# A change to a kernel

A Trainium2 kernel in Tile. Each change is traced through the code before it is run; then its result is given, and at the end why.

## The inputs

From the reference program:

~~~python
D_MODEL = 2048
BATCH = 1
SEQ = 256
DEPTH = 2
N_MIXERS = 2
N_LAYERS_A = (DEPTH + N_MIXERS - 1) // N_MIXERS
N_LAYERS_B = DEPTH // N_MIXERS
CHUNK = 64
EPS = 1e-6
A_HEADS = 8
A_DV = D_MODEL // A_HEADS
A_DK = A_DV // 2
A_QK = A_HEADS * A_DK
A_V = A_HEADS * A_DV
A_IN = 2 * A_QK + 2 * A_V + 4 * A_HEADS
B_EXPAND = 128
B_HEADS = D_MODEL // B_EXPAND
B_DK = B_EXPAND
B_DV = D_MODEL // B_HEADS
B_F = B_HEADS * B_DK
B_V = B_HEADS * B_DV
B_IN = 3 * B_F + 2 * B_V
D_FF = 5504
CONV_W = 3
kernel_name = "hybrid_mlstm_hgrn2_convglu_encoder"
_drawn_inputs = setup_inputs
def setup_inputs(seed: int = 0) -> dict:
    key = jax.random.key(seed)
    ks = jax.random.split(key, 20)
    f32 = jnp.float32
    nrm = lambda k, shape, scale: jax.random.normal(k, shape, f32) * scale
    i_bias = -3.0 + 0.1 * jax.random.normal(ks[0], (N_LAYERS_A, 2, A_HEADS), f32)
    f_bias = jnp.linspace(3.0, 6.0, A_HEADS, dtype=f32) + 0.1 * jax.random.normal(ks[1], (N_LAYERS_A, 2, A_HEADS), f32)
    b_gate = jnp.stack([i_bias[:, 0], f_bias[:, 0], i_bias[:, 1], f_bias[:, 1]], axis=1).reshape(N_LAYERS_A, 4 * A_HEADS)
    return {
        "x": jax.random.normal(ks[2], (BATCH, SEQ, D_MODEL), f32),
        "norm_mix_g": 1.0 + nrm(ks[3], (DEPTH, D_MODEL), 0.02),
        "norm_ffn_g": 1.0 + nrm(ks[4], (DEPTH, D_MODEL), 0.02),
        "mlstm_w_in": nrm(ks[5], (N_LAYERS_A, D_MODEL, A_IN), D_MODEL ** -0.5),
        "mlstm_b_gate": b_gate,
        "mlstm_head_g": 1.0 + nrm(ks[6], (N_LAYERS_A, A_V), 0.02),
        "mlstm_w_out": nrm(ks[7], (N_LAYERS_A, A_V, D_MODEL), A_V ** -0.5),
        "hgrn_w_in": nrm(ks[8], (N_LAYERS_B, D_MODEL, B_IN), D_MODEL ** -0.5),
        "hgrn_lb": nrm(ks[9], (DEPTH, B_F), 0.5),
        "hgrn_head_g": 1.0 + nrm(ks[10], (N_LAYERS_B, B_V), 0.02),
        "hgrn_w_out": nrm(ks[11], (N_LAYERS_B, B_V, D_MODEL), B_V ** -0.5),
        "ffn_w_up": nrm(ks[12], (DEPTH, D_MODEL, 2 * D_FF), D_MODEL ** -0.5),
        "ffn_conv_w": nrm(ks[13], (DEPTH, CONV_W, D_FF), CONV_W ** -0.5),
        "ffn_conv_b": nrm(ks[14], (DEPTH, D_FF), 0.02),
        "ffn_w_down": nrm(ks[15], (DEPTH, D_FF, D_MODEL), D_FF ** -0.5),
        "final_g": 1.0 + nrm(ks[16], (D_MODEL,), 0.02),
    }
def setup_inputs(seed=0):
    import zlib
    import numpy as np
    out = dict(_drawn_inputs(seed))
    spreads = {}
    factors = {'mlstm_head_g': 3.77,
     'hgrn_head_g': 21.318,
     'ffn_conv_b': 3.556,
     'final_g': 8.444,
     'norm_ffn_g': 3.522}
    for name, (base, spread) in spreads.items():
        noise = np.random.default_rng([zlib.crc32(name.encode()), seed]).standard_normal(out[name].shape)
        drawn = base * np.exp(spread * noise) if base else spread * noise
        out[name] = __import__('jax').numpy.asarray(drawn.astype(out[name].dtype))
    for name, factor in factors.items():
        out[name] = (out[name] * factor).astype(out[name].dtype)
    return out
~~~

## The kernel

This version passes the check below.

~~~python
from contextlib import ExitStack
import numpy as np
import concourse.bass as bass
import concourse.tile as tile
from concourse import mybir
F32 = mybir.dt.float32
F32R = mybir.dt.float32r
I32 = mybir.dt.int32
AF = mybir.ActivationFunctionType
ALU = mybir.AluOpType
PSUM = bass.MemoryType.PSUM
P = 128
T = 256
D = 2048
KT = D // P
FT = 5504 // P
FA = 22
FB = FT - FA
AH = 8
BH = 16
EPS = 1e-6
QSCALE = 128 ** -0.5
BIG = 1.0e4
NEG = -3.0e38
_COLS = [
    ("mix_g", 2 * KT), ("ffn_g", 2 * KT), ("a_head_g", KT), ("b_head_g", KT), ("final_g", KT),
    ("lb", 2 * KT), ("b_gate", 1), ("conv_b", 2 * FT), ("conv_w", 2 * 3 * FT),
]
OFF, _n = {}, 0
for _name, _w in _COLS:
    OFF[_name] = _n
    _n += _w
NPP = _n
STEP = 1.9
SPREAD = 2.4
LOOK = 3
RAW = 3
WB = 4
MIX = 4
FIRST = (0, 1, 2, 4, 7, 10, 13, 16)
LEVELS = (1, 2, 4, 8, 16, 32, 64)
C_ID, C_MF, C_MB, C_LV = 0, 128, 384, 640
NCST = C_LV + len(LEVELS) * P
def trunk_kernel(ctx, tc, xT, pp_d, cst_d, w_first, w_aq, w_ak, w_av, w_ao, w_aout,
                 w_bq, w_bv, w_bg, w_bout, w_up, w_down, out, mscr, stop=9):
    nc = tc.nc
    act, dve, pool, pe = nc.scalar, nc.vector, nc.gpsimd, nc.tensor
    keep = ctx.enter_context(tc.tile_pool(name="keep", bufs=1))
    wpool = ctx.enter_context(tc.tile_pool(name="wpool", bufs=1))
    ev = ctx.enter_context(tc.tile_pool(name="ev", bufs=1))
    psm = ctx.enter_context(tc.tile_pool(name="psm", bufs=4, space=PSUM))
    psa = ctx.enter_context(tc.tile_pool(name="psa", bufs=4, space=PSUM))
    pp = keep.tile([P, NPP], F32, name="pp")
    cst = keep.tile([P, NCST], F32, name="cst")
    ones = keep.tile([P, T], F32, name="ones")
    pad = keep.tile([P, 8], F32, name="pad")
    hmx = keep.tile([P, 2], F32, name="mhalf")
    hx = keep.tile([P, KT, T], F32, name="hx")
    hT = [hx[:, k] for k in range(KT)]
    ident = cst[:, C_ID:C_ID + P]
    def col(name, i):
        o = OFF[name] + i
        return pp[:, o:o + 1]
    def aux(name):
        return psa.tile([P, 512], F32, tag="aux", name=name)
    class Side:
        def __init__(self):
            self.now, self.jobs = 0.0, []
        def push(self, gen):
            self.jobs.append([gen, self.now])
        def step(self, job):
            try:
                job[1] = self.now + (next(job[0]) or STEP)
            except StopIteration:
                self.jobs.remove(job)
        def tick(self, dt):
            self.now += dt
            for job in list(self.jobs):
                if job[1] <= self.now:
                    self.step(job)
        def until(self, ready):
            while not ready():
                assert self.jobs
                for job in list(self.jobs):
                    self.step(job)
        def drain(self):
            self.until(lambda: not self.jobs)
    side = Side()
    class Chunk:
        def __init__(self, kind, src, nk, x, done, before=None, last=False):
            self.last = last
            self.kind, self.src, self.nk, self.x, self.done, self.before = kind, src, nk, x, done, before
            self.width = {"fm": 256, "tm": 512, "first": 512 + P}[kind]
    def split_weights(chunks):
        first = True
        for ch in chunks:
            total = ch.nk * ch.width
            cuts = [0]
            if ch.last and total % 1024:
                cuts.append(total % 1024)
            if first:
                cuts = [k * ch.width for k in FIRST]
            while cuts[-1] < total:
                cuts.append(min(total, cuts[-1] + 2048))
            step = ch.width if first else 1024
            for b0, b1 in zip(cuts, cuts[1:]):
                n = b1 - b0
                raw = wpool.tile([P, 2048], F32, tag="raw", bufs=RAW, name="raw")
                nc.sync.dma_start(raw[:, :n], ch.src[:, b0:b0 + n])
                if first:
                    k0, k1 = b0 // ch.width, b1 // ch.width
                    (nc.scalar if k0 < 2 else nc.sync).dma_start(hx[:, k0:k1], xT[:, k0:k1])
                    if k0 == 0:
                        nc.scalar.dma_start(pp[:, 0:KT], pp_d[:, 0:KT])
                for c0 in range(0, n, step):
                    m = min(step, n - c0)
                    wh = wpool.tile([P, 1024], F32R, tag="wh", bufs=WB, name="wh")
                    wl = wpool.tile([P, 1024], F32R, tag="wl", bufs=WB, name="wl")
                    r = raw[:, c0:c0 + m]
                    act.copy(wh[:, :m], r)
                    dve.tensor_tensor(wl[:, :m], r, wh[:, :m].bitcast(F32), ALU.subtract)
                    yield wh, wl, m // ch.width
            first = False
    def stream(chunks):
        pieces = split_weights(chunks)
        ready = []
        def fetch():
            p = next(pieces, None)
            if p is not None:
                ready.append(p)
        for _ in range(LOOK):
            fetch()
        for ch in chunks:
            if ch.before:
                ch.before()
            ps = [psm.tile([P, 512], F32, tag="mm", name="mm") for _ in range(3 if ch.kind == "first" else 2)]
            k = 0
            while k < ch.nk:
                fetch()
                wh, wl, n = ready.pop(0)
                if ch.last:
                    for f in range(2):
                        for kk in range(n):
                            x, c = ch.x(k + kk), kk * 256 + f * P
                            terms = ((wh, 0), (wl, 0), (wh, T))
                            for i, (w, o) in enumerate(terms):
                                pe.matmul(ps[f][:, 0:T], w[:, c:c + P], x[:, o:o + T], start=(k + kk == 0 and i == 0),
                                          stop=(k + kk == ch.nk - 1 and i == 2))
                    k += n
                    continue
                for kk in range(n):
                    x = ch.x(k)
                    st, sp = k == 0, k == ch.nk - 1
                    if ch.kind != "fm":
                        c = slice(kk * 512, (kk + 1) * 512)
                        for t in range(2):
                            xh, xl = x[:, t * P:(t + 1) * P], x[:, T + t * P:T + (t + 1) * P]
                            pe.matmul(ps[t], xh, wh[:, c], start=st, stop=False)
                            pe.matmul(ps[t], xh, wl[:, c], start=False, stop=False)
                            pe.matmul(ps[t], xl, wh[:, c], start=False, stop=sp)
                        if ch.kind == "first":
                            pe.matmul(ps[2], wh[:, 512:512 + P], x, start=st, stop=False)
                            pe.matmul(ps[2][:, 0:T], wl[:, 512:512 + P], x[:, 0:T], start=False, stop=sp)
                        side.tick(1.3)
                    else:
                        for f in range(len(ps)):
                            c = kk * ch.width + f * P
                            pe.matmul(ps[f], wh[:, c:c + P], x, start=st, stop=False)
                            pe.matmul(ps[f][:, 0:T], wl[:, c:c + P], x[:, 0:T], start=False, stop=sp)
                        side.tick(0.325 * len(ps))
                    k += 1
            ch.done(ps)
    def split(dst, src, gcol):
        act.activation(dst[:, 0:T], src, AF.Copy, scale=gcol)
        dve.scalar_tensor_tensor(dst[:, T:2 * T], src, gcol, dst[:, 0:T].bitcast(F32), ALU.mult, ALU.subtract)
    def fm_sum(ps, dst):
        b = ev.tile([P, T], F32, tag="b", bufs=3, name="b")
        act.copy(b, ps[:, T:2 * T])
        dve.tensor_tensor(dst, ps[:, 0:T], b, ALU.add)
    def fm_scaled(ps, R, dst, scale=None):
        fm_sum(ps, dst)
        if scale is None:
            dve.tensor_tensor(dst, dst, R, ALU.mult)
        else:
            dve.scalar_tensor_tensor(dst, dst, scale, R, ALU.mult, ALU.mult)
    def late(dst, src):
        tc.keep_in_program_order(nc.sync.dma_start(dst, src))
    class Norm:
        def __init__(self, gname, goff, final=False, first=False):
            self.first = first
            self.g, self.o, self.final = gname, goff, final
            self.xs, self.pc = [], None
        def add(self, k):
            if self.final:
                if k % 2 == 0:
                    self.xs.append(keep.tile([P, 2, T], F32, tag=f"xt{k}", name=f"hg{k}"))
                act.activation(self.xs[k // 2][:, k % 2], hT[k], AF.Copy, scale=col(self.g, self.o + k))
            else:
                t = keep.tile([P, 2 * T], F32R, tag=f"xt{k}", name=f"xt{k}")
                split(t, hT[k], col(self.g, self.o + k))
                self.xs.append(t)
            if self.first:
                return
            eng = dve if k >= KT - 2 else pool
            if k == 0:
                self.acc = ev.tile([P, T], F32, tag="acc", bufs=2, name="acc")
                eng.tensor_tensor(self.acc, hT[k], hT[k], ALU.mult)
                return
            s = ev.tile([P, T], F32, tag="sq", bufs=2, name="sq")
            eng.tensor_tensor(s, hT[k], hT[k], ALU.mult)
            if k < KT - 2 or not self.final:
                eng.tensor_tensor(self.acc, self.acc, s, ALU.add)
                s = self.acc
            if k >= (KT - 3 if self.final else KT - 1):
                if self.pc is None:
                    self.pc = [aux("pc") for _ in range(2)]
                for t in range(2):
                    pe.matmul(self.pc[t][:, 0:1], s[:, t * P:(t + 1) * P], ones[:, 0:1],
                              start=(k == KT - 3 or not self.final), stop=(k == KT - 1))
            if k == KT - 1:
                self.finish()
        def squares(self, i, mp):
            s = mp.tile([P, 4 * T], F32, tag="sq4", bufs=2, name="sq4")
            act.activation(s, hx[:, 4 * i:4 * i + 4].rearrange("p a b -> p (a b)"), AF.Square)
            if i == 0:
                self.acc4 = s
                return
            dve.tensor_tensor(self.acc4, self.acc4, s, ALU.add)
            if i == 3:
                a = self.acc4
                dve.tensor_tensor(a[:, 0:2 * T], a[:, 0:2 * T], a[:, 2 * T:4 * T], ALU.add)
                dve.tensor_tensor(a[:, 0:T], a[:, 0:T], a[:, T:2 * T], ALU.add)
                self.pc = [aux("pc") for _ in range(2)]
                for t in range(2):
                    pe.matmul(self.pc[t][:, 0:1], a[:, t * P:(t + 1) * P], ones[:, 0:1], start=True, stop=True)
                self.finish()
        def finish(self):
            self.rc = ev.tile([P, 2], F32, tag="rc", bufs=2, name="rc")
            for t in range(2):
                dve.tensor_scalar(self.rc[:, t:t + 1], self.pc[t][:, 0:1], 1.0 / D, EPS, ALU.mult, ALU.add)
            pool.tensor_tensor(self.rc, self.rc, hmx, ALU.pow)
            dg = ev.tile([P, T], F32, tag="sq", bufs=2, name="dg")
            for t in range(2):
                dve.tensor_scalar(dg[:, t * P:(t + 1) * P], ident, self.rc[:, t:t + 1], None, ALU.mult)
            self.pr = aux("pr")
            for t in range(2):
                pe.matmul(self.pr[:, t * P:(t + 1) * P], ones[:, 0:P], dg[:, t * P:(t + 1) * P], start=True, stop=True)
            self.R = ev.tile([P, T], F32, tag="R", bufs=2, name="R")
            act.copy(self.R, self.pr[:, 0:T])
        def x(self, k):
            return self.xs[k]
    def head_scale(ss, width):
        rs = ev.tile([P, 2], F32, tag="rs", bufs=6, name="rs")
        dve.tensor_scalar(rs, ss, 1.0 / width, EPS, ALU.mult, ALU.add)
        pool.tensor_tensor(rs, rs, hmx, ALU.pow)
        return rs
    def project(wsrc, nk, x, norm):
        def done(c):
            def f_(ps):
                for f in range(2):
                    k = 2 * c + f
                    if norm is not None and norm.final and c == 7:
                        dve.tensor_tensor(hT[k], hT[k], ps[f][:, 0:T], ALU.add)
                        norm.add(k)
                        continue
                    b = ev.tile([P, T], F32, tag="b", bufs=3, name="b")
                    act.copy(b, ps[f][:, T:2 * T])
                    dve.tensor_tensor(hT[k], hT[k], ps[f][:, 0:T], ALU.add)
                    dve.tensor_tensor(hT[k], hT[k], b, ALU.add)
                    if norm is not None:
                        norm.add(k)
            return f_
        return [Chunk("fm", wsrc(c), nk, x, done(c), last=(norm is not None and norm.final and c == 7))
                for c in range(8)]
    def slot(j, name, more=None):
        where = keep if j < KT else more
        return where.tile([P, 2 * T], F32R, tag=f"yt{j}", name=f"{name}{j}")
    def mlstm(norm, nxt):
        YT = [None] * KT
        H = 64
        stack, startup = ExitStack(), ExitStack()
        cp = tc.tile_pool(name="cols", bufs=1)
        box = {}
        def first_x(k):
            if k == len(norm.xs):
                norm.add(k)
            if k in (5, 9, 12, 15):
                if k == 5:
                    box["sp"] = startup.enter_context(tc.tile_pool(name="sp", bufs=1))
                norm.squares((5, 9, 12, 15).index(k), box["sp"])
                if k == 15:
                    startup.close()
            if k == 10:
                late(cst[:, 0:C_LV], cst_d[:, 0:C_LV])
                late(pp[:, KT:], pp_d[:, KT:])
            return norm.xs[k]
        def begin():
            c = stack.enter_context(cp)
            box["cc"] = c.tile([P, 2, H], F32, name="cc")
            box["emn"] = c.tile([P, 2, H], F32, name="emn")
            box["mp"] = stack.enter_context(tc.tile_pool(name="ml", bufs=1))
        def gates(ps):
            with tc.tile_pool(name="gt", bufs=1) as gp:
                R = norm.R
                gz = gp.tile([P, T], F32, name="gz")
                fm_scaled(ps, R, gz)
                dve.tensor_scalar(gz, gz, col("b_gate", 0), None, ALU.add)
                xf = gp.tile([H, T], F32, tag="xf", name="xf")
                e = gp.tile([H, T], F32, name="e")
                u = gp.tile([H, T], F32, tag="u", name="u")
                l = gp.tile([H, T], F32, tag="l", name="l")
                lf = gp.tile([H, T], F32, name="lf")
                dve.tensor_scalar(xf, gz[H:P], 0.0, None, ALU.min)
                act.activation(e, gz[H:P], AF.Abs)
                act.activation(e, e, AF.Exp, scale=-1.0)
                dve.tensor_scalar(u, e, 1.0, None, ALU.add)
                act.activation(l, u, AF.Ln)
                dve.scalar_tensor_tensor(e, u, 1.0, e, ALU.subtract, ALU.subtract)
                dve.reciprocal(u, u)
                dve.tensor_tensor(e, e, u, ALU.mult)
                dve.tensor_tensor(lf, xf, l, ALU.subtract)
                dve.tensor_tensor(lf, lf, e, ALU.add)
                B = gp.tile([H, T], F32, tag="l", name="B")
                pool.memset(B, 0.0)
                f_, b_ = slice(0, 32), slice(32, 64)
                scan = dve.tensor_tensor_scan
                scan(B[f_, 128:256], ones[f_, 128:256], lf[f_, 128:256], 0.0, ALU.mult, ALU.add)
                scan(B[f_, 126::-1], ones[f_, 0:127], lf[f_, 127:0:-1], 0.0, ALU.mult, ALU.subtract)
                scan(B[b_, 127::-1], ones[b_, 0:128], lf[b_, 127::-1], 0.0, ALU.mult, ALU.add)
                scan(B[b_, 129:256], ones[b_, 0:127], lf[b_, 128:255], 0.0, ALU.mult, ALU.subtract)
                C = gp.tile([H, T + 2], F32, name="C")
                M = gp.tile([H, T + 2], F32, tag="u", name="M")
                m = gp.tile([H, T], F32, tag="xf", name="m")
                dve.tensor_tensor(C[:, 1:T + 1], gz[0:H], B, ALU.subtract)
                dve.tensor_tensor(C[f_, 0:1], lf[f_, 0:1], B[f_, 0:1], ALU.subtract)
                dve.tensor_tensor(C[b_, T + 1:T + 2], lf[b_, T - 1:T], B[b_, T - 1:T], ALU.subtract)
                scan(M[f_, 0:T + 1], C[f_, 0:T + 1], C[f_, 0:T + 1], NEG, ALU.max, ALU.max)
                scan(M[b_, T + 1:0:-1], C[b_, T + 1:0:-1], C[b_, T + 1:0:-1], NEG, ALU.max, ALU.max)
                dve.tensor_tensor(m, B, M[:, 1:T + 1], ALU.add)
                pool.dma_start(mscr, M[:, 1:T + 1])
                def turn():
                    pt = aux("pt")
                    for t in range(2):
                        pe.transpose(pt[:, t * H:(t + 1) * H], C[:, 1 + t * P:1 + (t + 1) * P], ident[0:H, 0:H])
                        pe.transpose(pt[:, P + t * H:P + (t + 1) * H], m[:, t * P:(t + 1) * P], ident[0:H, 0:H])
                    act.copy(box["cc"], pt[:, 0:P].rearrange("p (a b) -> p a b", a=2))
                    act.activation(box["emn"], pt[:, P:2 * P].rearrange("p (a b) -> p a b", a=2), AF.Exp, scale=-1.0)
                turn()
        segs = [
            (0, 256, 0, 0, 0, cst[:, C_MF:C_MF + 256]),
            (256, 384, 1, 0, 128, cst[:, C_MF:C_MF + 128]),
            (384, 512, 0, 1, 0, cst[:, C_MB + 128:C_MB + 256]),
            (512, 768, 1, 1, 0, cst[:, C_MB:C_MB + 256]),
        ]
        def weights(hd):
            mp, cc = box["mp"], box["cc"]
            Mb = mp.tile([P, 2, T], F32, tag="Mb", bufs=2, name="Mb")
            for dr in range(2):
                r = dr * 32 + hd
                pool.dma_start(Mb[:, dr], mscr[r:r + 1].broadcast_to([P, T]))
            W = mp.tile([P, 768], F32, tag="W", bufs=2, name="W")
            for lo, hi, s, dr, t0, mk in segs:
                cs = cc[:, s, dr * 32 + hd:dr * 32 + hd + 1]
                dve.scalar_tensor_tensor(W[:, lo:hi], Mb[:, dr, t0:t0 + hi - lo], cs, mk, ALU.subtract, ALU.max)
            act.activation(W, W, AF.Exp, scale=-1.0)
            return W
        def head(st, j):
            mp, emn = box["mp"], box["emn"]
            hd = 2 * st["pr"] + j
            q, k, V, W = st["q"][j], st["k"][j], st["V"], st["W"][j]
            S = aux("S")
            for s in range(2):
                pe.matmul(S[:, s * T:(s + 1) * T], k[:, s * P:(s + 1) * P], q, start=True, stop=True)
            for lo, hi, s, dr, t0, mk in segs:
                dve.tensor_tensor(W[:, lo:hi], W[:, lo:hi], S[:, s * T + t0:s * T + t0 + hi - lo], ALU.mult)
            Wh = mp.tile([P, 768], F32R, tag="Wh", bufs=2, name="Wh")
            Wl = mp.tile([P, 768], F32R, tag="Wl", bufs=2, name="Wl")
            act.copy(Wh, W)
            dve.tensor_tensor(Wl, W, Wh.bitcast(F32), ALU.subtract)
            yield 3.9
            y = mp.tile([P, 2, T], F32, tag="y", bufs=2, name="y")
            for t, dr, terms in ((0, 0, ((0, 0),)), (0, 1, ((384, 0), (512, 1))),
                                 (1, 0, ((128, 0), (256, 1))), (1, 1, ((640, 1),))):
                pn = aux("pn")
                parts = [(w[:, o:o + P], v[:, s, j, :]) for o, s in terms for w, v in ((Wh, V[0]), (Wh, V[1]), (Wl, V[0]))]
                for i, (w, v) in enumerate(parts):
                    pe.matmul(pn[:, 0:258], w, v, start=(i == 0), stop=(i == len(parts) - 1))
                rd = mp.tile([P, 1], F32, tag="rd", bufs=4, name="rd")
                act.activation(rd, pn[:, 256:257], AF.Abs)
                dve.tensor_tensor(rd, rd, emn[:, t, dr * 32 + hd:dr * 32 + hd + 1], ALU.max)
                dve.reciprocal(rd, rd)
                if dr == 0:
                    act.activation(y[:, t], pn[:, 0:256], AF.Copy, scale=rd)
                else:
                    dve.scalar_tensor_tensor(y[:, t], pn[:, 0:256], rd, y[:, t], ALU.mult, ALU.add)
                yield 1.3
            ss = mp.tile([P, 2], F32, tag="ss", bufs=2, name="ss")
            for t in range(2):
                jk = ev.tile([P, T], F32, tag="jk", bufs=1, name="jk")
                act.activation(jk, y[:, t], AF.Square, accum_out=ss[:, t:t + 1])
            st["y"][j] = (y, head_scale(ss, 256))
        def finish(st):
            for j in range(2):
                while st["y"][j] is None:
                    yield
                y, rs = st["y"][j]
                pz = aux("pz")
                for t in range(2):
                    dve.scalar_tensor_tensor(y[:, t], y[:, t], rs[:, t:t + 1], st["sg"][:, t, j * T:(j + 1) * T],
                                             ALU.mult, ALU.mult)
                yield
                for t in range(2):
                    for v in range(2):
                        pe.transpose(pz[:, v * T + t * P:v * T + (t + 1) * P], y[:, t, v * P:(v + 1) * P], ident)
                for v in range(2):
                    i = 2 * (2 * st["pr"] + j) + v
                    YT[i] = slot(i, "ya")
                    split(YT[i], pz[:, v * T:(v + 1) * T], col("a_head_g", i))
                yield
        chunks = []
        for pr in range(AH // 2):
            st = dict(pr=pr, y=[None, None], W=[None, None])
            def done_v(ps, st=st):
                Vh = box["mp"].tile([P, 2, 2, 258], F32R, tag="Vh", bufs=1, name="Vh")
                Vl = box["mp"].tile([P, 2, 2, 258], F32R, tag="Vl", bufs=1, name="Vl")
                for t in range(2):
                    act.copy(Vh[:, t, :, 256:258], pad[:, 0:4].rearrange("p (a b) -> p a b", a=2))
                    act.copy(Vl[:, t, :, 256:258], pad[:, 4:8].rearrange("p (a b) -> p a b", a=2))
                    v, sc = ps[t].rearrange("p (a b) -> p a b", a=2), norm.rc[:, t:t + 1]
                    act.activation(Vh[:, t, :, 0:256], v, AF.Copy, scale=sc)
                    dve.scalar_tensor_tensor(Vl[:, t, :, 0:256], v, sc, Vh[:, t, :, 0:256].bitcast(F32),
                                             ALU.mult, ALU.subtract)
                st["V"] = (Vh, Vl)
            def done_q(ps, st=st):
                st["q"] = [box["mp"].tile([P, T], F32, tag="q", bufs=2, name="q") for _ in range(2)]
                for j in range(2):
                    fm_scaled(ps[j], norm.R, st["q"][j], QSCALE)
                for j in range(2):
                    st["W"][j] = weights(2 * st["pr"] + j)
            def done_k(ps, st=st):
                st["k"] = [box["mp"].tile([P, T], F32, tag="k", bufs=2, name="k") for _ in range(2)]
                for j in range(2):
                    fm_scaled(ps[j], norm.R, st["k"][j])
                    side.push(head(st, j))
            def done_o(ps, st=st):
                sg = box["mp"].tile([P, 2, 512], F32, tag="sg", bufs=1, name="sg")
                for t in range(2):
                    act.activation(sg[:, t], ps[t], AF.Sigmoid, scale=norm.rc[:, t:t + 1])
                st["sg"] = sg
                side.push(finish(st))
            def done_first(ps, done_v=done_v):
                done_v(ps[0:2])
                gates(ps[2])
            if pr == 0:
                chunks.append(Chunk("first", w_first, KT, first_x, done_first, begin))
            else:
                chunks.append(Chunk("tm", w_av[pr - 1], KT, norm.x, done_v))
            chunks.append(Chunk("fm", w_aq[pr], KT, norm.x, done_q))
            chunks.append(Chunk("fm", w_ak[pr], KT, norm.x, done_k))
            chunks.append(Chunk("tm", w_ao[pr], KT, norm.x, done_o))
        def yx(k):
            side.until(lambda: YT[k] is not None)
            return YT[k]
        def end():
            side.drain()
            stack.close()
        tail = project(lambda c: w_aout[c], KT, yx, nxt)
        tail[1].before = end
        return chunks + tail
    def hgrn(norm, nxt):
        YT = [None] * KT
        stack = ExitStack()
        box = {}
        def begin():
            mp = box["mp"] = stack.enter_context(tc.tile_pool(name="hg", bufs=1))
            late(cst[:, C_LV:], cst_d[:, C_LV:])
            lb = box["lb"] = mp.tile([P, KT], F32, name="lb")
            oml = box["oml"] = mp.tile([P, KT], F32, name="oml")
            t0 = mp.tile([P, 2, KT], F32, name="t0")
            t1 = mp.tile([P, KT], F32, name="t1")
            raw = pp[:, OFF["lb"]:OFF["lb"] + 2 * KT].rearrange("p (a b) -> p a b", a=2)
            dve.tensor_tensor(t1, raw[:, 0], raw[:, 1], ALU.max)
            for i in range(2):
                dve.tensor_tensor(t0[:, i], raw[:, i], t1, ALU.subtract)
            act.activation(t0, t0, AF.Exp)
            dve.tensor_tensor(t1, t0[:, 0], t0[:, 1], ALU.add)
            dve.reciprocal(t1, t1)
            for i in range(2):
                dve.tensor_tensor(t0[:, i], t0[:, i], t1, ALU.mult)
            dve.tensor_tensor(lb, t0[:, 0], t0[:, 1], ALU.add)
            dve.tensor_tensor(lb, lb, t0[:, 0], ALU.subtract)
            dve.tensor_scalar(oml, lb, -1.0, 1.0, ALU.mult, ALU.add)
        def blocks(z, h, a, b):
            v = z[:, 0:2 * (T + h)].rearrange("k (p x) -> k p x", p=2)[:, :, a:b]
            return v.rearrange("k p (m j) -> k m p j", j=2 * h)[:, :, :, 0:h]
        def gview(g, n, start, h):
            v = g[:, start:start + 2 * (n - 1)].rearrange("k (p x) -> k p x", p=2)[:, :, 0::2]
            return v.rearrange("k p m -> k m p").unsqueeze(3).broadcast_to([P, n // 2, 2, h])
        def take(hd, what, ps):
            mp = box["mp"]
            st = heads[hd]
            if what == 0:
                st["q"] = mp.tile([P, T], F32, tag="q", bufs=2, name="q")
                fm_scaled(ps, norm.R, st["q"], box["oml"][:, hd:hd + 1])
                st["QK"] = mp.tile([P, 1152], F32, tag="QK", bufs=2, name="QK")
                st["G"] = mp.tile([P, 768], F32, tag="G0", bufs=2, name="G")
                return
            dr = what - 1
            lb, oml = box["lb"], box["oml"]
            QZ, KZ, G = st["QK"][:, 0:512], st["QK"][:, 512:1024], st["G"]
            z = mp.tile([P, T], F32, tag="z", bufs=2, name="z")
            fm_scaled(ps, norm.R, z)
            g = G[:, dr * T:(dr + 1) * T]
            kz = KZ[:, dr * T:(dr + 1) * T]
            act.activation(g, z, AF.Sigmoid)
            act.activation(kz, z, AF.Sigmoid, scale=-1.0)
            dve.tensor_scalar(g, g, oml[:, hd:hd + 1], lb[:, hd:hd + 1], ALU.mult, ALU.add)
            pool.tensor_tensor(QZ[:, (1 - dr) * T:(2 - dr) * T], st["q"], g, ALU.mult)
            if dr == 0:
                pool.tensor_copy(G[:, 512:768], g)
            else:
                st["ks"] = mp.tile([P, T], F32, tag="ks", bufs=2, name="ks")
                pool.tensor_tensor(st["ks"], KZ[:, 0:T], KZ[:, T:2 * T], ALU.add)
                side.push(head(hd))
        def head(hd):
            mp = box["mp"]
            st = heads[hd]
            QZ, KZ = st["QK"][:, 0:640], st["QK"][:, 512:1152]
            q, ks, G = st["q"], st["ks"], st["G"]
            AT = mp.tile([P, 4, P], F32, tag="AT", bufs=2, name="AT")
            pool.memset(AT[:, 0::3], 0.0)
            def put(ps, mask):
                dve.copy_predicated(AT[:, 0::3], mask.bitcast(I32).unsqueeze(1).broadcast_to([P, 2, P]),
                                    ps[:, 0:T].rearrange("p (a b) -> p a b", a=2))
            def gather(z, h, tag):
                m = mp.tile([P, T], F32, tag=tag, bufs=MIX, name=tag)
                dve.tensor_copy(m.rearrange("k (m p j) -> k m p j", p=2, j=h), blocks(z, h, 0, T))
                return m
            km, qm = gather(KZ, 1, "km"), gather(QZ, 1, "qm")
            pd = aux("pd")
            for t in range(2):
                c = slice(t * P, (t + 1) * P)
                pe.matmul(pd[:, c], ks[:, c], q[:, c], start=True, stop=True)
            put(pd, ident)
            step = SPREAD if hd < BH - 2 else STEP
            yield step
            n = T
            for li, h in enumerate(LEVELS):
                pd = aux("pd")
                qa, ka = blocks(QZ, h, 0, T), blocks(KZ, h, 0, T)
                for t in range(2):
                    c = slice(t * P, (t + 1) * P)
                    pe.matmul(pd[:, c], km[:, c], qm[:, c], start=True, stop=True)
                dve.tensor_tensor(ka, ka, gview(G, n, 1, h), ALU.mult)
                dve.tensor_tensor(qa, qa, gview(G, n, n + 1, h), ALU.mult)
                if h < 64:
                    km, qm = gather(KZ, 2 * h, "km"), gather(QZ, 2 * h, "qm")
                    n //= 2
                    G2 = mp.tile([P, 3 * n], F32, tag=f"G{h}", bufs=2, name="G2")
                    pool.tensor_tensor(G2, G[:, 0:6 * n:2], G[:, 1:6 * n:2], ALU.mult)
                    G = G2
                put(pd, cst[:, C_LV + li * P:C_LV + (li + 1) * P])
                yield step
            pd = aux("pd")
            pe.matmul(pd[:, 0:P], KZ[:, 0:P], QZ[:, T + P:2 * T], start=True, stop=True)
            pe.matmul(pd[:, P:T], KZ[:, T + P:2 * T], QZ[:, 0:P], start=True, stop=True)
            act.copy(AT[:, 1:3], pd[:, 0:T].rearrange("p (a b) -> p a b", a=2))
            yield
            while "V" not in st["qd"]:
                yield
            V, j = st["qd"]["V"], hd % 4
            py = aux("py")
            y = mp.tile([P, T], F32, tag="y", bufs=4, name="y")
            ss = mp.tile([P, 2], F32, tag="ss", bufs=2, name="ss")
            for t in range(2):
                c = slice(t * P, (t + 1) * P)
                for s in range(2):
                    pe.matmul(py[:, c], AT[:, 2 * s + t], V[:, s, j * P:(j + 1) * P], start=(s == 0), stop=(s == 1))
            act.copy(y, py[:, 0:T])
            for t in range(2):
                jk = ev.tile([P, T], F32, tag="jk", bufs=1, name="jk")
                act.activation(jk[:, 0:P], y[:, t * P:(t + 1) * P], AF.Square, accum_out=ss[:, t:t + 1])
            st["y"] = (y, head_scale(ss, 128))
        def finish(qd, four):
            for j in range(4):
                hd = 4 * qd + j
                while "y" not in heads[hd]:
                    yield
                y, rs = heads[hd]["y"]
                for t in range(2):
                    c = slice(t * P, (t + 1) * P)
                    dve.scalar_tensor_tensor(y[:, c], y[:, c], rs[:, t:t + 1], four["sg"][:, t, j * P:(j + 1) * P],
                                             ALU.mult, ALU.mult)
                yield
                pz = aux("pz")
                for t in range(2):
                    c = slice(t * P, (t + 1) * P)
                    pe.transpose(pz[:, c], y[:, c], ident)
                YT[hd] = slot(hd, "yb")
                split(YT[hd], pz[:, 0:T], col("b_head_g", hd))
        heads = [dict() for _ in range(BH)]
        chunks = []
        for qd in range(BH // 4):
            four = dict()
            def done_v(ps, four=four):
                four["V"] = box["mp"].tile([P, 2, 512], F32, tag="V", bufs=1, name="V")
                for t in range(2):
                    act.activation(four["V"][:, t], ps[t], AF.Copy, scale=norm.rc[:, t:t + 1])
            def done_g(ps, four=four, qd=qd):
                sg = four["sg"] = box["mp"].tile([P, 2, 512], F32, tag="sg", bufs=1, name="sg")
                for t in range(2):
                    act.activation(sg[:, t], ps[t], AF.Sigmoid, scale=norm.rc[:, t:t + 1])
                    dve.scalar_tensor_tensor(sg[:, t], ps[t], norm.rc[:, t:t + 1], sg[:, t], ALU.mult, ALU.mult)
                side.push(finish(qd, four))
            for i in range(6):
                if i == 3:
                    chunks.append(Chunk("tm", w_bv[qd], KT, norm.x, done_v))
                def done_i(ps, i=i, qd=qd):
                    for f in range(2):
                        r = 2 * i + f
                        take(4 * qd + r // 3, r % 3, ps[f])
                chunks.append(Chunk("fm", w_bq[6 * qd + i], KT, norm.x, done_i, begin if not chunks else None))
            for j in range(4):
                heads[4 * qd + j]["qd"] = four
            chunks.append(Chunk("tm", w_bg[qd], KT, norm.x, done_g))
        def yx(k):
            side.until(lambda: YT[k] is not None)
            return YT[k]
        def end():
            side.drain()
            stack.close()
        tail = project(lambda c: w_bout[c], KT, yx, nxt)
        tail[1].before = end
        return chunks + tail
    def ffn(layer, norm, nxt):
        stack = ExitStack()
        box = {}
        chunks = []
        def begin():
            box["mp"] = stack.enter_context(tc.tile_pool(name="ff", bufs=1))
        def done_up(f, i, GT):
            def go(ps):
                mp, R = box["mp"], norm.R
                a = mp.tile([P, T], F32, tag="a", bufs=2, name="a")
                v = mp.tile([P, T], F32, tag="v", bufs=2, name="v")
                c = mp.tile([P, T], F32, tag="c", bufs=2, name="c")
                fm_scaled(ps[0], R, a)
                fm_scaled(ps[1], R, v)
                cw = [col("conv_w", (layer * 3 + w) * FT + f) for w in range(3)]
                dve.tensor_scalar(c, a, cw[1], col("conv_b", layer * FT + f), ALU.mult, ALU.add)
                dve.scalar_tensor_tensor(c[:, 1:T], a[:, 0:T - 1], cw[0], c[:, 1:T], ALU.mult, ALU.add)
                dve.scalar_tensor_tensor(c[:, 0:T - 1], a[:, 1:T], cw[2], c[:, 0:T - 1], ALU.mult, ALU.add)
                act.activation(c, c, AF.Gelu)
                dve.tensor_tensor(c, c, v, ALU.mult)
                g = slot(i, "g", mp)
                act.copy(g[:, 0:T], c)
                dve.tensor_tensor(g[:, T:2 * T], c, g[:, 0:T].bitcast(F32), ALU.subtract)
                GT.append(g)
            return go
        for part, (f0, nf) in enumerate(((0, FA), (FA, FB))):
            GT = []
            for i in range(nf):
                chunks.append(Chunk("fm", w_up[layer, f0 + i], KT, norm.x, done_up(f0 + i, i, GT),
                                    begin if f0 + i == 0 else None))
            chunks += project(lambda c: w_down[layer, c][:, f0 * 256:(f0 + nf) * 256], nf,
                              lambda k, GT=GT: GT[k], nxt if part else None)
        return chunks, stack.close
    pool.memset(ones, 1.0)
    pool.memset(hmx, -0.5)
    pool.memset(pad, 0.0)
    pool.memset(pad[:, 0:4:2], 1.0)
    idle = aux("idle")
    for _ in range(8):
        pe.matmul(idle[:, 0:P], ones[:, 0:P], ones[:, 0:P], start=True, stop=True)
    n0, n1, n2, n3 = Norm("mix_g", 0, first=True), Norm("ffn_g", 0), Norm("mix_g", KT), Norm("ffn_g", KT)
    nf = Norm("final_g", 0, final=True)
    chunks = mlstm(n0, n1)
    if stop > 1:
        c, close0 = ffn(0, n1, n2)
        chunks += c
    if stop > 2:
        c = hgrn(n2, n3)
        b = c[0].before
        def swap():
            close0()
            b()
        c[0].before = swap
        chunks += c
    if stop > 3:
        c, close1 = ffn(1, n3, nf)
        chunks += c
    stream(chunks)
    side.drain()
    if stop > 3:
        order = ((0, pool), (2, dve), (3, dve), (1, pool), (4, dve), (5, dve), (6, dve), (7, dve))
        for n, (c, eng) in enumerate(order):
            r = (nf.R if eng is pool else nf.pr[:, 0:T]).unsqueeze(1).broadcast_to([P, 2, T])
            eng.tensor_tensor(nf.xs[c], nf.xs[c], r, ALU.mult)
            (nc.sync if n % 2 else nc.scalar).dma_start(out[c], nf.xs[c])
        close1()
    else:
        for c in range(KT // 2):
            nc.sync.dma_start(out[c], hx[:, 2 * c:2 * c + 2])
        if stop == 2:
            close0()
def _cols(w, width):
    K, N = w.shape
    v = w.reshape(K // P, P, N // width, width).transpose(2, 1, 0, 3)
    return np.ascontiguousarray(v).reshape(N // width, P, (K // P) * width)
def _pcol(v):
    return np.asarray(v).reshape(-1, P).T
def _constants():
    c = np.zeros((P, NCST), np.float32)
    s, t = np.arange(P)[:, None], np.arange(P)[None, :]
    c[:, C_ID:C_ID + P] = s == t
    c[:, C_MF:C_MF + P] = np.where(s > t, BIG, 0.0)
    c[:, C_MB + P:C_MB + 2 * P] = np.where(s < t, BIG, 0.0)
    for i, h in enumerate(LEVELS):
        c[:, C_LV + i * P:C_LV + (i + 1) * P] = (s // (2 * h) == t // (2 * h)) & (s // h != t // h)
    return c
def layout(x, norm_mix_g, norm_ffn_g, mlstm_w_in, mlstm_b_gate, mlstm_head_g, mlstm_w_out, hgrn_w_in, hgrn_lb,
           hgrn_head_g, hgrn_w_out, ffn_w_up, ffn_conv_w, ffn_conv_b, ffn_w_down, final_g):
    A = np.asarray
    wa, wb = A(mlstm_w_in)[0], A(hgrn_w_in)[0]
    wg = np.zeros((D, P), np.float32)
    bg = np.zeros((P, 1), np.float32)
    for i, r in enumerate((0, 64, 32, 96)):
        wg[:, r:r + AH] = wa[:, 6144 + i * AH:6144 + (i + 1) * AH]
        bg[r:r + AH, 0] = A(mlstm_b_gate)[0, i * AH:(i + 1) * AH]
    up = A(ffn_w_up).reshape(2, KT, P, 2, FT, P).transpose(0, 4, 2, 1, 3, 5)
    qfb = np.stack([wb[:, o:o + 2048].reshape(D, BH, P) for o in (0, 6144, 8192)], axis=2).reshape(D, 3 * 2048)
    parts = dict(mix_g=_pcol(norm_mix_g), ffn_g=_pcol(norm_ffn_g), a_head_g=_pcol(mlstm_head_g),
                 b_head_g=_pcol(hgrn_head_g), final_g=_pcol(final_g), lb=_pcol(hgrn_lb), b_gate=bg,
                 conv_b=_pcol(ffn_conv_b), conv_w=_pcol(ffn_conv_w))
    return dict(
        xT=np.ascontiguousarray(A(x)[0].T.reshape(KT, P, T).transpose(1, 0, 2)),
        pp=np.ascontiguousarray(np.concatenate([parts[n] for n, _ in _COLS], axis=1)),
        cst=_constants(),
        w_first=np.concatenate([wa[:, 2048:2560].reshape(KT, P, 512), wg.reshape(KT, P, P)], axis=2)
        .transpose(1, 0, 2).reshape(P, KT * (512 + P)),
        w_aq=_cols(wa[:, 0:1024], 256), w_ak=_cols(wa[:, 1024:2048], 256),
        w_av=_cols(wa[:, 2560:4096], 512), w_ao=_cols(wa[:, 4096:6144], 512),
        w_aout=_cols(A(mlstm_w_out)[0], 256),
        w_bq=_cols(qfb, 256),
        w_bv=_cols(wb[:, 2048:4096], 512), w_bg=_cols(wb[:, 4096:6144], 512),
        w_bout=_cols(A(hgrn_w_out)[0], 256),
        w_up=np.ascontiguousarray(up).reshape(2, FT, P, KT * 256),
        w_down=np.stack([_cols(A(ffn_w_down)[i], 256) for i in range(2)]),
    )
def build(nc, ins, out_shape=(KT // 2, P, 2, T), **kw):
    ap = {k: nc.dram_tensor("in_" + k, a.shape, mybir.dt.from_np(a.dtype), kind="ExternalInput").ap()
          for k, a in ins.items()}
    out = nc.dram_tensor("out", out_shape, F32, kind="ExternalOutput").ap()
    mscr = nc.dram_tensor("mscr", (64, T), F32, kind="Internal").ap()
    with tile.TileContext(nc, schedule_with_timeline_sim=True) as tc:
        with ExitStack() as ctx:
            trunk_kernel(ctx, tc, ap["xT"], ap["pp"], ap["cst"], ap["w_first"], ap["w_aq"], ap["w_ak"], ap["w_av"],
                         ap["w_ao"], ap["w_aout"], ap["w_bq"], ap["w_bv"], ap["w_bg"],
                         ap["w_bout"], ap["w_up"], ap["w_down"], out, mscr, **kw)
def kernel(**inputs):
    import concourse.bacc as bacc
    from concourse.bass_utils import run_bass_kernel_spmd
    ins = layout(**inputs)
    nc = bacc.Bacc("TRN2", target_bir_lowering=False, num_devices=1)
    build(nc, ins)
    r = run_bass_kernel_spmd(nc, [{"in_" + k: a for k, a in ins.items()}], core_ids=[0])
    got = r.results[0]["out"]
    return np.ascontiguousarray(got.transpose(0, 2, 1, 3).reshape(D, T).T).reshape(1, T, D)
~~~

## The check

Each version is built for the chip and then run in the instruction-level simulator with its race detector on. The run must end, and the outputs must be finite and agree with the reference within bounds. A version can fail by a data race, a semaphore race, a deadlock, NaN or inf, wrong values, a read of memory that it has not written, or a refusal by the build. The simulator fills memory that was never written with NaN and refuses most reads of bytes that still belong to an earlier tile. Tile gives a tile its slot at its first write; tiles of one tag take their slots in the order in which the code first writes them, while other ready work may be reordered; a deadlock over slots is found when the kernel is built. The race detector takes semaphore waits and drains, with what follows from them, as order. Queue order serves between TensorE's matmuls and transposes, except in the row-tile case below; on another engine it does not order a compute instruction's write after an earlier compute instruction's read, whatever the distance. It also counts as data races, when nothing orders them, two engines on one PSUM bank and 32-partition quadrant, reads included; two matmuls from different row tiles of one tiling mode into one bank and quadrant; and two Pool instructions in which different Q7 cores both read or both write the same 16 partitions, the cores being counted from each operand's start partition. A wait on an engine's compute instruction covers its earlier compute instructions. Most reads of SBUF or PSUM bytes last written under another tensor's name are refused, padding included.

## Change 1, to the kernel above

~~~diff
--- before.py
+++ after.py
@@ -36,11 +36,12 @@
 LOOK = 3
 RAW = 3
 WB = 4
-MIX = 4
+MIX = 5
 FIRST = (0, 1, 2, 4, 7, 10, 13, 16)
-LEVELS = (1, 2, 4, 8, 16, 32, 64)
+HALF = 64
+LEVELS = (1, 2, 4, 8, 16, 32, HALF)
 C_ID, C_MF, C_MB, C_LV = 0, 128, 384, 640
-NCST = C_LV + len(LEVELS) * P
+NCST = C_LV + (len(LEVELS) - 1) * HALF
 def trunk_kernel(ctx, tc, xT, pp_d, cst_d, w_first, w_aq, w_ak, w_av, w_ao, w_aout,
                  w_bq, w_bv, w_bg, w_bout, w_up, w_down, out, mscr, stop=9):
     nc = tc.nc
@@ -525,42 +526,58 @@
         def head(hd):
             mp = box["mp"]
             st = heads[hd]
+            while hd and "done" not in heads[hd - 1]:
+                yield 0.3
             QZ, KZ = st["QK"][:, 0:640], st["QK"][:, 512:1152]
             q, ks, G = st["q"], st["ks"], st["G"]
             AT = mp.tile([P, 4, P], F32, tag="AT", bufs=2, name="AT")
-            pool.memset(AT[:, 0::3], 0.0)
-            def put(ps, mask):
-                dve.copy_predicated(AT[:, 0::3], mask.bitcast(I32).unsqueeze(1).broadcast_to([P, 2, P]),
-                                    ps[:, 0:T].rearrange("p (a b) -> p a b", a=2))
+            AD = mp.tile([P, 2, HALF], F32, tag="AD", bufs=2, name="AD")
             def gather(z, h, tag):
                 m = mp.tile([P, T], F32, tag=tag, bufs=MIX, name=tag)
                 dve.tensor_copy(m.rearrange("k (m p j) -> k m p j", p=2, j=h), blocks(z, h, 0, T))
                 return m
-            km, qm = gather(KZ, 1, "km"), gather(QZ, 1, "qm")
-            pd = aux("pd")
-            for t in range(2):
-                c = slice(t * P, (t + 1) * P)
-                pe.matmul(pd[:, c], ks[:, c], q[:, c], start=True, stop=True)
-            put(pd, ident)
+            def product(pd, k, q, flip=0):
+                for b in range(4):
+                    o, c = b % 2 * HALF, b // 2 * HALF
+                    e = b ^ flip
+                    pe.matmul(pd[o:o + HALF, c:c + HALF], k[:, b * HALF:(b + 1) * HALF], q[:, e * HALF:(e + 1) * HALF],
+                              start=True, stop=True)
+            def both(ps):
+                return ps.rearrange("p (a b) -> p a b", a=2)
             step = SPREAD if hd < BH - 2 else STEP
+            mask = [cst[:, C_LV + i * HALF:C_LV + (i + 1) * HALF].bitcast(I32).unsqueeze(1).broadcast_to([P, 2, HALF])
+                    for i in range(6)]
+            ms, n = [(gather(KZ, 1, "km"), gather(QZ, 1, "qm"))], T
             yield step
-            n = T
             for li, h in enumerate(LEVELS):
-                pd = aux("pd")
                 qa, ka = blocks(QZ, h, 0, T), blocks(KZ, h, 0, T)
-                for t in range(2):
-                    c = slice(t * P, (t + 1) * P)
-                    pe.matmul(pd[:, c], km[:, c], qm[:, c], start=True, stop=True)
                 dve.tensor_tensor(ka, ka, gview(G, n, 1, h), ALU.mult)
                 dve.tensor_tensor(qa, qa, gview(G, n, n + 1, h), ALU.mult)
-                if h < 64:
-                    km, qm = gather(KZ, 2 * h, "km"), gather(QZ, 2 * h, "qm")
+                if h < HALF:
+                    ms.append((gather(KZ, 2 * h, "km"), gather(QZ, 2 * h, "qm")))
                     n //= 2
                     G2 = mp.tile([P, 3 * n], F32, tag=f"G{h}", bufs=2, name="G2")
                     pool.tensor_tensor(G2, G[:, 0:6 * n:2], G[:, 1:6 * n:2], ALU.mult)
                     G = G2
-                put(pd, cst[:, C_LV + li * P:C_LV + (li + 1) * P])
+                if li == 2:
+                    pd = aux("pd")
+                    for i in (2, 1, 0):
+                        product(pd[:, (i + 1) * P:(i + 2) * P], *ms[i])
+                    product(pd[:, 0:P], ks, q)
+                    act.copy(AD, both(pd[:, 0:P]))
+                    for i in range(3):
+                        dve.copy_predicated(AD, mask[i], both(pd[:, (i + 1) * P:(i + 2) * P]))
                 yield step
+            pd = aux("pd")
+            for i in (6, 5, 4, 3):
+                product(pd[:, (i - 3) * P:(i - 2) * P], *ms[i], i == 6)
+            for i in (3, 4, 5):
+                dve.copy_predicated(AD, mask[i], both(pd[:, (i - 3) * P:(i - 2) * P]))
+            src = both(pd[:, 3 * P:4 * P])
+            st["done"] = True
+            for o in (0, HALF):
+                act.copy(AT[o:o + HALF, 0::3, HALF - o:P - o], src[o:o + HALF])
+                act.copy(AT[o:o + HALF, 0::3, o:o + HALF], AD[o:o + HALF])
             pd = aux("pd")
             pe.matmul(pd[:, 0:P], KZ[:, 0:P], QZ[:, T + P:2 * T], start=True, stop=True)
             pe.matmul(pd[:, P:T], KZ[:, T + P:2 * T], QZ[:, 0:P], start=True, stop=True)
@@ -715,8 +732,9 @@
     c[:, C_ID:C_ID + P] = s == t
     c[:, C_MF:C_MF + P] = np.where(s > t, BIG, 0.0)
     c[:, C_MB + P:C_MB + 2 * P] = np.where(s < t, BIG, 0.0)
-    for i, h in enumerate(LEVELS):
-        c[:, C_LV + i * P:C_LV + (i + 1) * P] = (s // (2 * h) == t // (2 * h)) & (s // h != t // h)
+    for i, h in enumerate(LEVELS[:-1]):
+        same = (s // (2 * h) == t // (2 * h)) & (s // h != t // h)
+        c[:, C_LV + i * HALF:C_LV + (i + 1) * HALF] = same[:, :HALF] | same[:, HALF:]
     return c
 def layout(x, norm_mix_g, norm_ffn_g, mlstm_w_in, mlstm_b_gate, mlstm_head_g, mlstm_w_out, hgrn_w_in, hgrn_lb,
            hgrn_head_g, hgrn_w_out, ffn_w_up, ffn_conv_w, ffn_conv_b, ffn_w_down, final_g):
~~~

### Trace

1. Hunks in order.
- Constants: `MIX` 4→5 (slots of tags "km", "qm"); `HALF = 64`; `NCST` = 640 + 6·64 = 1024, was 1536.
- `head`: a wait on `heads[hd-1]["done"]`; the memset of `AT` and `put` go; new tile `AD` [128,2,64], bufs 2.
- `product`: four 64×64 matmuls (K=128, M=64, N=64) into partitions 0 or 64 of an "aux" tile.
- Gathers are kept in `ms`; products run in two batches, at `li == 2` and after the loop; `AD` is filled by one `act.copy` and six `copy_predicated`; four `act.copy` fill `AT[:, 0::3]`.
- `_constants`: six masks of width 64.

2. Do the 5 slots of "km" suffice inside one head? One engine, `dve`, writes them, in code order.
- Before the loop: ms[0]. li=0, 1, 2: ms[1], ms[2], ms[3]. Four are live.
- The batch at li=2 reads ms[2], ms[1], ms[0] and `ks`, `q`, all already written. Those three are released once the matmuls end.
- li=3 writes ms[4], the fifth slot. li=4 and 5 write ms[5], ms[6], which need two of the slots of ms[0..2]. Their readers come earlier in the code.
- li=6 (h=64) gathers nothing. Peak need is 4 if the first batch has run, 5 with ms[4] early. "qm" counts the same.

3. Across heads. `st["done"] = True` is set after the second batch and its `copy_predicated` are traced. Head hd+1 gathers its ms[0] only after that, so every live "km" tile has its readers earlier in the code. With `MIX = 5` no slot cycle forms here.

4. Does the serial order of heads starve other tags? `side.tick` per "fm" chunk is 16·0.65 = 10.4; per "tm" chunk 16·1.3 = 20.8. Chunk ends in a quad, from its start: i0 10.4, i1 20.8, i2 31.2, v 52, i3 62.4, i4 72.8, i5 83.2, g 104.
- Pushes (r%3 = 2): r=2 at 20.8, r=5 at 31.2, r=8 at 72.8, r=11 at 83.2.
- A head below `BH - 2` yields 8 times `SPREAD` = 2.4, rounded up to ticks: 2.6 each, about 20.8 until "done".
- Head 0: 21.4 to about 42.3. Head 1: about 42.3 to 63.1 or a tick later. Head 2: 73.4 to 94. Head 3: 94 to 115, that is 11 into the next quad.

5. Tags "q", "QK", "G0" have bufs 2. `take(hd, 0)` happens at r=0 (10.4), r=3 (20.8), r=6 (62.4), r=9 (72.8).
- At 62.4 head 2 writes q, then G and QK (r=7). Live: head 1's tiles, still being traced; head 0's last `QK` read was traced near 42.3. One slot is freeable.
- At 72.8 head 3 needs head 1's slot; head 1's last `KZ`, `QZ` matmuls were traced near 64.
- At 114.4 head 4 writes q only (r=0); head 2 finished at 94. At 124.8 head 4 writes QK, G (r=1) and head 5 takes q (r=3); head 3 finished near 115 to 117.
- "ks": head 2's at 72.8, head 3's at 83.2; head 1's was read at its li=2, near 50. Free in time.

6. Two tags with bufs 1: "V" and "sg", not the only ones.
- V of quad q is written at 52, its last reader, head 3's `py` matmuls, is traced near 116 to 118. The next V comes at 156. In order.
- Head 0 waits in `while "V" not in st["qd"]` until 52 while holding `AT`; head 1 first writes `AT` at 63. Two slots are enough. `AD` of head 0 is released by the copies at 42.
- "sg" is written at 104; `finish` ends near 122, the next one at 208. "y" (bufs 4): head 3's at 117, head 4's near 160. No conflict.
- Last quad: `yx(k)` calls `side.until`, which steps every job; the waiting head yields 0.3 and its predecessor advances, so the trace ends and `YT[15]` is filled before the matmul that reads it.
- "aux": each `pd` is written and read within one generator step, so no bank is held across a yield.

7. PSUM. `pd` is one 2 KiB bank; columns reach 4·128 = 512. For b = 0..3: (o, c) = (0,0), (64,0), (0,64), (64,64). Every matmul has `start=True, stop=True`. The Trainium skill, "PSUM — Partial Sum Buffer", states that this clears the written-bits over the bank and quadrants but leaves the data, so earlier blocks survive. All 16 matmuls cover partitions 0..127 and columns 0..511. The operands start at partition 0 with K=128: one row tile. The outputs at 0 and 64 are column tiles, which the same page allows in one bank.

8. Two engines on one bank? First batch: `act.copy(AD, both(pd[:, 0:P]))` then `dve.copy_predicated(AD, ...)`: ordered by the write on `AD`. Second batch: `dve` reads `pd[:, 0:384]`, `act` reads `src = pd[:, 384:512]`. The first copy, `AT[0:64, 0::3, 64:128]` from `src[0:64]`, does not touch `AD`. Both are Tile instructions on one tile, and Tile's bank tracking serializes same-bank pairs of two engines within a tensor. The order of products (6,5,4,3) puts no matmul after a read. This closes by the tracker, not by data.

9. Coverage of `AT`. Block 0 and 3 (`0::3`), o=0: columns 64:128 from `src`, 0:64 from `AD`. o=64: columns 0:64 from `src`, 64:128 from `AD`. All written, so the memset is not needed. Blocks 1, 2 come from the unchanged copy. Input and output start on the same partition. `AD` is fully written by `act.copy` before any predicated write.

10. Values. Block b = 2t + half lands at partitions 64·half, columns 64·t; `both` gives index a = t, matching `AT[:, 0::3]` index t. Level order: old level li multiplied `km`, `qm` gathered before that level's multiplies; ms[li] is gathered at the same point. Old mask li pairs with ms[li]: `pd[:, (i+1)P:]` with `mask[i]` in batch one, `(i-3)P` in batch two.
- For h ≤ 32 the old mask lies within diagonal 64-blocks. `same[:, :64] | same[:, 64:]` gives, for row s, the columns of its own half. The old mask was the same for both t, as the broadcast keeps it.
- h=64: `flip` = True, b ^ 1: keys of half 0 against queries of half 1 go to partitions 0:64 and then columns 64:128. This equals the old off-diagonal mask.
- Diagonal: `ks·q` fills all of `AD`; the six masks overwrite every pair s≠t inside a 64-block, each once, leaving only s=t. Same as `put(pd, ident)`.
- `G`, `n`: n = 256 at li=0, halved six times, as before.

11. Operands and space. `copy_predicated`: `AD` and mask in SBUF from partition 0, one PSUM input, shape [128,2,64]. The mask columns 640..1024 are written by `late(cst[:, C_LV:], ...)` in `begin`, under the name `cst`. SBUF: +1 KiB each for "km", "qm", +1 KiB for `AD` (2·512 B), −2 KiB for `cst`: net +1 KiB per partition in this phase. The full total is not formed; the growth is small.

12. Weighing. No slot cycle in steps 2 to 6, no unwritten read, values equal to the old version. The riskiest new access is the `act.copy` from `src` beside the `dve` reads of the same `pd` bank, closed by Tile's same-bank serialization. Next is head 1 finishing around 63, just after `take` at 62.4, closed because head 0's slots are free under `bufs=2`. The version is expected to pass.

Verdict before the run: it passes the check (chance of passing: 80 in 100).

### Result

The version passed the check. It also gave the right result on a Trainium2 chip.

## Why change 1 passed

A near version deadlocked:

~~~text
DeadlockException: Deadlock detected!
Tile km_10900 (needed by I-10901, InstTensorCopy from kernel.py::535) is waiting for a slot of tag 'km' (without tag= or offset=, a tile's tag is its name) of pool 'hg' (bufs=6); all of that tag's slots are held by km_10754, km_10828, km_10836, km_10860, km_10868, km_10892.
Tile qm_10902 (needed by I-10903, InstTensorCopy from kernel.py::535) is waiting for a slot of tag 'qm' (without tag= or offset=, a tile's tag is its name) of pool 'hg' (bufs=6); all of that tag's slots are held by qm_10756, qm_10830, qm_10838, qm_10862, qm_10870, qm_10894.
[cut]
~~~

From that version to this one:

~~~diff
--- before.py
+++ after.py
@@ -37,5 +37,5 @@
 RAW = 3
 WB = 4
-MIX = 6
+MIX = 5
 FIRST = (0, 1, 2, 4, 7, 10, 13, 16)
 HALF = 64
@@ -527,7 +527,9 @@
             mp = box["mp"]
             st = heads[hd]
+            while hd and "done" not in heads[hd - 1]:
+                yield 0.3
             QZ, KZ = st["QK"][:, 0:640], st["QK"][:, 512:1152]
             q, ks, G = st["q"], st["ks"], st["G"]
-            AT = mp.tile([P, 4, P], F32, tag="AT", bufs=1, name="AT")
+            AT = mp.tile([P, 4, P], F32, tag="AT", bufs=2, name="AT")
             AD = mp.tile([P, 2, HALF], F32, tag="AD", bufs=2, name="AD")
             def gather(z, h, tag):
@@ -573,4 +575,5 @@
                 dve.copy_predicated(AD, mask[i], both(pd[:, (i - 3) * P:(i - 2) * P]))
             src = both(pd[:, 3 * P:4 * P])
+            st["done"] = True
             for o in (0, HALF):
                 act.copy(AT[o:o + HALF, 0::3, HALF - o:P - o], src[o:o + HALF])
~~~

The weak place is the slot count of tags "km" and "qm". The change keeps gathers alive in `ms` until a batched `product`, so one head holds four tiles at once: ms[0..3] at `li == 2`, ms[3..6] before the second batch. `while hd and "done" not in heads[hd - 1]: yield 0.3`, with `st["done"] = True` after the second batch, keeps one head in that window, so `MIX = 5` is enough.

The near version lacks both lines, and its message shows all six "km" slots held. Two heads, pushed 10.4 apart, interleave. The code order is the earlier head's ms[3] and ms[4], the later head's ms[0], then ms[5], ms[1], ms[6]: six tiles. The seventh, the later head's ms[2], is likely km_10900; the ids (10754 alone, then pairs) fit.

The deciding rule comes from the check's statement: tiles of one tag are first written in code order. The later head's first `pd = aux("pd")` precedes the earlier head's second one, and its first write reads ms[2]. The slots free only after one of those two batches, so the cycle likely closes through "aux"; the printed message is cut before naming it. The printed part of the message does not name `AT`; `bufs=1` together with the wait was not run.

The trace in hindsight. Step 3 decided it, with the count of four live tiles from step 2. Step 5 is false at "At 114.4 head 4 writes q only (r=0)" and "At 124.8 head 4 writes QK, G (r=1)": chunk i=0 holds r=0 and r=1, so q, G and QK are all first written at 114.4, and 124.8 holds r=2 and r=3. The finding survives: head 2's slots were free by about 95, with head 3 holding the other. Step 8 rested on Tile's same-bank serialization, which the kernel's lines do not show; the race detector's pass settles that doubt for the check. Step 11 left the SBUF total unformed; the build found room.

To carry over. When a change batches the readers of a pool tag inside a generator that `side` interleaves with other copies of itself, count the live tiles across all overlapping copies in traced order, not per copy. Check also whether the releasing matmuls write a tile of another shared tag that comes later in code order.
